# A change to a kernel

A Trainium2 kernel in Tile. Each change is traced through the code before it is run; then its result is given, and at the end why.

## The inputs

From the reference program:

~~~python
D_MODEL = 1024
BATCH = 1
SEQ = 512
DEPTH = 1
CHUNK = 64
EPS = 1e-6
ATT_HEADS = 16
ATT_KV_HEADS = 2
HEAD_DIM = 64
ATT_GROUP = ATT_HEADS // ATT_KV_HEADS
ATT_WIDTH = ATT_HEADS * HEAD_DIM
KV_WIDTH = ATT_KV_HEADS * HEAD_DIM
WINDOW = 128
WINDOW_CHUNKS = WINDOW // CHUNK
KEY_BLOCK = (WINDOW_CHUNKS + 1) * CHUNK
ROPE_DIM = HEAD_DIM // 4
ROPE_THETA = 500000.0
SG_BLOCK = 128
SG_GROUPS = 8
SG_WIDTH = 1024
SG_GROUP_WIDTH = SG_WIDTH // SG_GROUPS
N_BRANCHES = 2
IN_SIZES = [ATT_WIDTH, KV_WIDTH, KV_WIDTH, ATT_WIDTH,
            SG_WIDTH, SG_WIDTH, SG_WIDTH,
            N_BRANCHES * D_MODEL]
IN_WIDTH = int(sum(IN_SIZES))
IN_SPLITS = [int(s) for s in np.cumsum(IN_SIZES)[:-1]]
N_META = 16
D_MIX = D_MODEL
D_POOL = D_MIX // 4
POOL_WINDOWS = (2, 4, 8, 16)
POOL_GROUPS = len(POOL_WINDOWS)
POOL_GW = D_POOL // POOL_GROUPS
D_CONV = D_MIX // 4
CONV_K = 31
D_RNN = D_MIX - D_POOL - D_CONV
RG_HEADS = 8
RG_HD = D_RNN // RG_HEADS
RG_CONV_K = 4
RG_C = 8.0
def setup_inputs(seed=0):
    out = dict(first_inputs(seed))
    for name, value in second_inputs(seed + 1).items():
        if name != "x":
            out[name + "_2"] = value
    return out
def setup_inputs(seed=0):
    import zlib
    import numpy as np
    out = dict(_drawn_inputs(seed))
    spreads = {}
    factors = {'b_merge': 23.925,
     'att_sinks': 48.332,
     'sg_ln_g': 8.0,
     'sg_ln_b': 40.453,
     'convb_dw_b_2': 5.869,
     'convb_ln_g_2': 3.67,
     'convb_ln_b_2': 8.0,
     'rg_b_a_2': 62.499,
     'rg_b_x_2': 42.084,
     'sg_b': 3.02}
    for name, (base, spread) in spreads.items():
        noise = np.random.default_rng([zlib.crc32(name.encode()), seed]).standard_normal(out[name].shape)
        drawn = base * np.exp(spread * noise) if base else spread * noise
        out[name] = __import__('jax').numpy.asarray(drawn.astype(out[name].dtype))
    for name, factor in factors.items():
        out[name] = (out[name] * factor).astype(out[name].dtype)
    return out
~~~

## The kernel

This version passes the check below. Parts that the changes do not touch are left out, as marked.

~~~python
from collections import deque
from contextlib import ExitStack
import numpy as np
import concourse.bass as bass
import concourse.tile as tile
from concourse import mybir
from concourse.masks import make_identity
from concourse._compat import with_exitstack
F32 = mybir.dt.float32
F32R = mybir.dt.float32r
AF = mybir.ActivationFunctionType
ALU = mybir.AluOpType
AX = mybir.AxisListType
PSUM = bass.MemoryType.PSUM
EPS = 1e-6
S = 512
D = 1024
NM = 16
T2 = S + NM
NEG = -1e30
C_BM, C_PS, C_DW, C_DB, C_LG, C_LB, C_RW, C_RB, C_BA, C_BX, C_LAM, C_N = (
    0, 16, 18, 80, 82, 84, 86, 102, 106, 110, 114, 118)
class Weights:
    def __init__(self, nc, pool, chunks):
        self.nc, self.pool, self.chunks = nc, pool, chunks
        self.raw_free = deque(["r0", "r1"])
        self.sets = deque([(pool, "w0"), (pool, "w1")])
        self.raw = {}
        self.ready = {}
        self.retired = set()
        self.n_dma = self.n_split = self.n_get = 0
    def load(self, most=9):
        while self.n_dma < len(self.chunks) and self.raw_free and self.n_dma < most + self.n_get:
            ap, a, b = self.chunks[self.n_dma]
            tag = self.raw_free.popleft()
            t = self.pool.tile([128, a, b], F32, tag=tag, name="raw")
            self.nc.sync.dma_start(out=t, in_=ap)
            self.raw[self.n_dma] = (t, tag)
            self.n_dma += 1
    def split(self):
        nc = self.nc
        _, a, b = self.chunks[self.n_split]
        raw, rtag = self.raw.pop(self.n_split)
        pool, tag = self.sets.popleft()
        t = pool.tile([128, 2, a, b], F32R, tag=tag, name="wsp")
        h = a // 2
        for s in (slice(0, h), slice(h, a)):
            nc.scalar.activation(out=t[:, 0, s, :], in_=raw[:, s, :], func=AF.Copy)
            nc.vector.tensor_tensor(out=t[:, 1, s, :], in0=raw[:, s, :],
                                    in1=t[:, 0, s, :].bitcast(F32), op=ALU.subtract)
        self.raw_free.append(rtag)
        self.ready[self.n_split] = (t, (pool, tag))
        self.n_split += 1
    def pump(self):
        self.load()
        if self.n_split < self.n_dma and self.sets and self.n_split < self.n_get + 3:
            self.split()
            self.load()
    def get(self):
        while self.n_split <= self.n_get:
            self.load()
            self.split()
        i = self.n_get
        self.n_get += 1
        t, key = self.ready.pop(i)
        return t, key
    def release(self, key):
        if key[1] not in self.retired:
            self.sets.append(key)
    def lend(self, tag):
        self.retired.discard(tag)
        self.sets.append((self.pool, tag))
    def retire(self, tag):
        self.retired.add(tag)
        self.sets = deque(k for k in self.sets if k[1] != tag)
@with_exitstack
def two_blocks_kernel(ctx: ExitStack, tc: tile.TileContext, d, out):
    nc = tc.nc
    ctx.enter_context(tc.manual_schedule())
    cp = ctx.enter_context(tc.tile_pool(name="cp", bufs=1))
    sp = ctx.enter_context(tc.tile_pool(name="sp", bufs=1))
    gbp = ctx.enter_context(tc.tile_pool(name="gbp", bufs=2))
    pp = ctx.enter_context(tc.tile_pool(name="pp", bufs=2))
    tfp = ctx.enter_context(tc.tile_pool(name="tfp", bufs=2))
    trp = ctx.enter_context(tc.tile_pool(name="trp", bufs=1))
    sm = ctx.enter_context(tc.tile_pool(name="sm", bufs=4))
    pm = ctx.enter_context(tc.tile_pool(name="pm", bufs=4, space=PSUM))
    pt = ctx.enter_context(tc.tile_pool(name="pt", bufs=2, space=PSUM))
    def slot(i, shape, dt, name):
        return sp.tile(shape, dt, tag=f"S{i}", name=name)
    def bank(shape=(128, 512)):
        return pm.tile(list(shape), F32, tag="mm", name="mm")
    def bank2(shape):
        return pt.tile(list(shape), F32, tag="t2", name="t2")
    act = nc.scalar.activation
    tt = nc.vector.tensor_tensor
    ts = nc.vector.tensor_scalar
    stt = nc.vector.scalar_tensor_tensor
    mm = nc.tensor.matmul
    def f32(ap):
        return ap.bitcast(F32)
    w_in, w_in2 = d["w_in"], d["w_in_2"]
    def ca(w, c, r=0):
        return (w[r:r + 1024, c:c + 256].rearrange("(k p) n -> p k n", p=128), 8, 256)
    def cb(w, c, r=0):
        return [(w[r + 512 * h:r + 512 * h + 512, c:c + 512].rearrange("(k p) n -> p k n", p=128), 4, 512)
                for h in range(2)]
# ... lines 108 to 119 left out
    def c_up(q):
        return [ca(d["w_up_2"], 1024 * q + 256 * i) for i in range(4)]
    def c_dn(q):
        return cb(d["w_down_2"], 0, 1024 * q) + cb(d["w_down_2"], 512, 1024 * q)
    chunks += c_up(0) + c_up(1) + c_dn(0) + c_up(2) + c_dn(1) + c_up(3) + c_dn(2) + c_dn(3)
    W = Weights(nc, sp, chunks)
    pending = []
    now = [0]
    auto = [True]
    def later(fn, n=1, prio=1):
        pending.append((now[0] + n, prio, len(pending), fn))
    def tick():
        now[0] += 1
        due = sorted((e for e in pending if e[0] <= now[0]), key=lambda e: (e[0], e[1], e[2]))
        for e in due:
            pending.remove(e)
        for e in due:
            e[3]()
        if auto[0]:
            W.pump()
    load = nc.sync.dma_start
    xt = slot(2, [128, 4, 1024], F32, "xt")
    for t in range(2):
        load(out=xt[:, t, :], in_=d["x"][t * 128:(t + 1) * 128, :])
    g1 = gbp.tile([128, 1024], F32, tag="gb", name="g1")
    load(out=g1, in_=d["norm_g"].partition_broadcast(128))
    W.load(1)
    for t in range(2, 4):
        load(out=xt[:, t, :], in_=d["x"][t * 128:(t + 1) * 128, :])
    ident = cp.tile([128, 128], F32, name="ident")
    make_identity(nc, ident)
    cols = cp.tile([128, C_N], F32, name="cols")
    cs = gbp.tile([128, 2, 512], F32, tag="gb", name="cs")
    permf = tfp.tile([128, 512], F32, tag="tf", name="permf")
    maskf = pp.tile([128, 1024], F32, tag="p", name="maskf")
    ind = cp.tile([128, 128], F32, name="ind")
    sink = cp.tile([128, 16], F32, name="sink")
    load(out=permf[:, 0:128], in_=d["perm"])
    load(out=cs, in_=d["rope"].rearrange("a p n -> p a n"))
    load(out=maskf[64:66, :], in_=d["maskk"])
    load(out=ind[64:66, :], in_=d["ind"])
# ... lines 161 to 163 left out
    nsink = cp.tile([128, 16], F32, name="nsink")
    nh = cp.tile([128, 1], F32, name="nh")
    nc.gpsimd.memset(nh, -0.5)
    perm = cp.tile([128, 128], F32R, name="perm")
    def rstd_of(ss, n, scale=1.0 / D):
        ms = sm.tile([128, 1], F32, tag="ms", name="ms")
        ts(out=ms[:n], in0=ss, scalar1=scale, scalar2=EPS, op0=ALU.mult, op1=ALU.add)
        rs = sm.tile([128, 1], F32, tag="rs", name="rs")
        nc.gpsimd.tensor_tensor(out=rs[:n], in0=ms[:n], in1=nh[:n], op=ALU.pow)
        return rs
    def rms(x, n, g, dst, junk):
        ss = sm.tile([128, 1], F32, tag="ss", name="ss")
        act(out=junk, in_=x, func=AF.Square, accum_out=ss[:n])
        rs = rstd_of(ss[:n], n)
        stt(out=dst, in0=x, scalar=rs[:n], in1=g[:n], op0=ALU.mult, op1=ALU.mult)
    def tr8(nat, n, hi, lo, c0):
        t2 = bank2([128, 8, 128])
        for k in range(8):
            nc.tensor.transpose(t2[:, k, 0:n], nat[0:n, k * 128:(k + 1) * 128], ident[0:n, 0:n])
        act(out=hi[:, :, c0:c0 + n], in_=t2[:, :, 0:n], func=AF.Copy)
        tt(out=lo[:, :, c0:c0 + n], in0=t2[:, :, 0:n], in1=f32(hi[:, :, c0:c0 + n]), op=ALU.subtract)
    def split2(hi, lo, src, scale=None):
        if scale is None:
            act(out=hi, in_=src, func=AF.Copy)
            tt(out=lo, in0=src, in1=f32(hi), op=ALU.subtract)
        else:
            act(out=hi, in_=src, func=AF.Copy, scale=scale)
            stt(out=lo, in0=src, scalar=scale, in1=f32(hi), op0=ALU.mult, op1=ALU.subtract)
    def mmT(parts, w, m, xh, xl, nk=8, mid=True):
        c = slice(m * 128, m * 128 + 128)
        for k in range(nk):
            for ps, s in parts:
                mm(ps, w[:, 0, k, c], xh[:, k, s], start=(k == 0), stop=False)
                mm(ps, w[:, 0, k, c], xl[:, k, s], start=False, stop=False)
            if mid and k == nk * 3 // 4 - 1:
                tick()
        for k in range(nk):
            for ps, s in parts:
                mm(ps, w[:, 1, k, c], xh[:, k, s], start=False, stop=(k == nk - 1))
    def mmN(ps, w, k0, xh, xl, t, start, stop, nk=4, kk=None):
        c = slice(t * 128, t * 128 + 128)
        ks = list(range(nk)) if kk is None else kk
        for i, k in enumerate(ks):
            mm(ps, xh[:, k0 + k, c], w[:, 0, k, :], start=start and i == 0, stop=False)
            mm(ps, xl[:, k0 + k, c], w[:, 0, k, :], start=False, stop=False)
            mm(ps, xh[:, k0 + k, c], w[:, 1, k, :], start=False, stop=stop and i == len(ks) - 1)
    full = slice(0, 512)
    hT = slot(0, [128, 8, 512], F32R, "hTh"), slot(1, [128, 8, 512], F32R, "hTl")
    for t in range(4):
        rms(xt[:, t, :], 128, g1, xt[:, t, :], slot(3, [128, 1024], F32, "junk"))
    W.pump()
    for t in range(4):
        tr8(xt[:, t, :], 128, hT[0], hT[1], t * 128)
    nc.vector.tensor_copy(perm, permf[:, 0:128])
    ts(out=nsink, in0=sink, scalar1=-1.0, scalar2=None, op0=ALU.mult)
    kt = slot(4, [128, 4096], F32R, "kt")
    KH = kt[:, 0:2048].rearrange("p (g m k) -> p g m k", g=2, m=4)
    KS = kt[:, 2048:3072].rearrange("p (g k) -> p g k", g=2)
    pTl = kt[:, 3072:4096].rearrange("p (b n) -> p b n", b=2)
    vt = slot(7, [128, 4096], F32R, "vt")
    VP = vt[:, 0:3072].rearrange("p (l m g c) -> p l m g c", l=2, m=4, g=2)
    pTh = vt[:, 3072:4096].rearrange("p (b n) -> p b n", b=2)
    for g in range(2):
        nc.vector.tensor_copy(KH[64:66, g, :, :], maskf[64:66, :].rearrange("p (m k) -> p m k", m=4))
    zero = cp.tile([128, 64], F32, name="zero")
    nc.gpsimd.memset(zero, 0.0)
    for c in (0, 128):
        nc.gpsimd.tensor_copy(VP[:, :, :, :, c:c + 64].rearrange("p l m g c -> p (l m g) c"),
                              zero.unsqueeze(1).to_broadcast([128, 16, 64]))
    aT = slot(2, [128, 8, 512], F32, "aT")
    uT = slot(3, [128, 8, 512], F32, "uT")
    hs = {}
    hst = [slot(5 + i, [128, 4, 2, 512], F32R, "hs") for i in range(2)]
    for i in range(2):
        nc.vector.tensor_copy(hst[i][64:66, :, 0, :].rearrange("p s (m q) -> p s m q", m=4),
                              ind[64:66, :].unsqueeze(1).unsqueeze(1).to_broadcast([2, 4, 4, 128]))
    def rope(ps, done):
        qh = trp.tile([128, T2], F32R, tag="qh", name="qh")
        ql = trp.tile([128, T2], F32R, tag="ql", name="ql")
        t1 = tfp.tile([128, 512], F32, tag="tf", name="t1")
        split2(qh[:, full], ql[:, full], ps)
        tt(out=t1, in0=ps, in1=cs[:, 0, :], op=ALU.mult)
        def rot():
            p2 = bank()
            mm(p2, perm, qh[:, full], start=True, stop=False)
            mm(p2, perm, ql[:, full], start=False, stop=True)
            t2 = tfp.tile([128, 512], F32, tag="tf", name="t2")
            tt(out=t2, in0=p2, in1=cs[:, 1, :], op=ALU.mult)
            tt(out=t1, in0=t1, in1=t2, op=ALU.add)
            done(t1)
        later(rot, 2)
    def k_done(t1):
        for g in range(2):
            src = t1[g * 64:g * 64 + 64, :]
            own = KS[g * 64:g * 64 + 64, g, :]
            act(out=own, in_=src, func=AF.Copy)
            if g == 0:
                act(out=KS[64:128, 0, :], in_=src, func=AF.Copy)
        for g in range(2):
            src = t1[g * 64:g * 64 + 64, :]
            own = KS[g * 64:g * 64 + 64, g, :]
            tt(out=KS[0:64, g, :], in0=src, in1=f32(own), op=ALU.subtract)
            act(out=KH[0:64, g, 1:4, 0:128], in_=src[:, 0:384].rearrange("p (m k) -> p m k", m=3), func=AF.Copy)
            act(out=KH[0:64, g, 1:4, 128:256], in_=src[:, 128:512].rearrange("p (m k) -> p m k", m=3), func=AF.Copy)
            act(out=KH[0:64, g, 0, :], in_=src[:, 0:256], func=AF.Copy)
    def q_done(j):
        Q, jj = divmod(j, 2)
        def f(t1):
            h = hs[Q] = hst[Q % 2]
            for par in range(2):
                s = 2 * jj + par
                src = t1[par * 64:par * 64 + 64, :]
                act(out=h[0:64, s, :, :], in_=src.unsqueeze(1).to_broadcast([64, 2, 512]), func=AF.Copy)
                if par:
                    act(out=h[64:128, s, 1, :], in_=src, func=AF.Copy)
                own = h[par * 64:par * 64 + 64, s, 1, :]
                tt(out=h[64:128, s, 1, :], in0=src, in1=f32(own), op=ALU.subtract)
        return f
    def v_tile(ps):
        t1 = tfp.tile([128, 512], F32, tag="tf", name="vT")
        act(out=t1, in_=ps, func=AF.Copy)
        def f():
            p2 = bank([128, 4, 2, 64])
            for m in range(4):
                nc.tensor.transpose(p2[:, m, :, :].rearrange("p g c -> p (g c)"),
                                    t1[:, m * 128:m * 128 + 128], ident)
            split2(VP[:, 0, :, :, 64:128], VP[:, 1, :, :, 64:128], p2)
        later(f, 2)
    def score(Q, m):
        g, h = Q // 2, hs[Q]
        q = slice(m * 128, m * 128 + 128)
        k0 = max(m - 1, 0)
        sc = bank2([128, 4, 256])
        for s in range(4):
            mm(sc[:, s, :], h[0:66, s, 0, q], KH[0:66, g, m, :], start=True, stop=False)
            mm(sc[:, s, :], h[:, s, 1, q], KS[:, g, k0 * 128:k0 * 128 + 256], start=False, stop=True)
        mx = sm.tile([128, 4], F32, tag="mx", name="mx")
        nc.vector.tensor_reduce(out=mx, in_=sc, axis=AX.X, op=ALU.max)
        neg = sm.tile([128, 4], F32, tag="neg", name="neg")
        stt(out=neg, in0=mx, scalar=-0.125, in1=nsink[:, 4 * Q:4 * Q + 4], op0=ALU.mult, op1=ALU.min)
        dsk = sm.tile([128, 4], F32, tag="dsk", name="dsk")
        tt(out=dsk, in0=sink[:, 4 * Q:4 * Q + 4], in1=neg, op=ALU.add)
        p = pp.tile([128, 4, 256], F32, tag="p", name="p")
        den = sm.tile([128, 4], F32, tag="den", name="den")
        es = sm.tile([128, 4], F32, tag="es", name="es")
        nk = 256 if m else 128
        for s in range(4):
            act(out=p[:, s, 0:nk], in_=sc[:, s, 0:nk], func=AF.Exp, scale=0.125, bias=neg[:, s:s + 1],
                accum_out=den[:, s:s + 1])
        act(out=es, in_=dsk, func=AF.Exp)
        tt(out=den, in0=den, in1=es, op=ALU.add)
        rd = sm.tile([128, 4], F32, tag="rd", name="rd")
        nc.vector.reciprocal(out=rd, in_=den)
        for s in range(4):
            ts(out=p[:, s, 0:nk], in0=p[:, s, 0:nk], scalar1=rd[:, s:s + 1], scalar2=None, op0=ALU.mult)
        later(lambda: probT(Q, m, p), 3)
    def probT(Q, m, p):
        nb = 2 if m else 1
        t2 = bank2([128, 2, 512])
        for b in range(nb):
            for s in range(4):
                o = ((s % 2) * 2 + s // 2) * 128
                nc.tensor.transpose(t2[:, b, o:o + 128], p[:, s, b * 128:b * 128 + 128], ident)
        for b in range(nb):
            split2(pTh[:, b, :], pTl[:, b, :], t2[:, b, :])
        later(lambda: pv(Q, m), 2, 0)
    def pv(Q, m):
        g = Q // 2
        k0 = max(m - 1, 0)
        nb = 2 if m else 1
        ps = bank()[:, 0:256]
        n = 6 * nb
        i = 0
        for b in range(nb):
            for par in range(2):
                vs_ = slice(64 - 64 * par, 192 - 64 * par)
                r = slice(par * 256, par * 256 + 256)
                for vl, pr in ((0, pTh), (0, pTl), (1, pTh)):
                    mm(ps, VP[:, vl, k0 + b, g, vs_], pr[:, b, r], start=(i == 0), stop=(i == n - 1))
                    i += 1
        act(out=aT[:, 2 * Q:2 * Q + 2, m * 128:m * 128 + 128],
            in_=ps.rearrange("p (j q) -> p j q", j=2), func=AF.Copy)
    halves = (slice(0, 256), slice(256, 512))
    def projT(w, m, hv=False):
        ps = bank()
        if hv:
            for s in halves:
                mmT([(ps[:, s], s)], w, m, hT[0], hT[1], mid=(s is halves[1]))
        else:
            mmT([(ps, full)], w, m, hT[0], hT[1])
        return ps
    cur = {}
    def unit_q(j):
        if j % 2 == 0:
            cur["w"] = W.get()
        rope(projT(cur["w"][0], j % 2), q_done(j))
        if j % 2:
            W.release(cur["w"][1])
    def unit_u(j):
        if j % 2 == 0:
            cur["w"] = W.get()
        ps = projT(cur["w"][0], j % 2)
        act(out=uT[:, j, :], in_=ps, func=AF.Copy)
        if j % 2:
            W.release(cur["w"][1])
    w, key = W.get()
    rope(projT(w, 0, True), k_done)
    tick()
    v_tile(projT(w, 1))
    W.release(key)
    tick()
    unit_q(0)
    tick()
    unit_q(1)
    tick()
    lam = cols[:, C_LAM:C_LAM + 4]
    sv = cp.tile([128, 8, 4], F32, name="sv")
    nl, e_, z_, z2, po, spl, ncl, cl = (sv[:, i, :] for i in range(8))
    ts(out=nl, in0=lam, scalar1=-1.0, scalar2=None, op0=ALU.mult)
    tt(out=e_, in0=lam, in1=nl, op=ALU.max)
    act(out=e_, in_=e_, func=AF.Exp, scale=-1.0)
    ts(out=z_, in0=e_, scalar1=2.0, scalar2=None, op0=ALU.add)
    nc.vector.reciprocal(out=z_, in_=z_)
    tt(out=z_, in0=z_, in1=e_, op=ALU.mult)
    tt(out=z2, in0=z_, in1=z_, op=ALU.mult)
    ts(out=po, in0=z2, scalar1=1.0 / 19, scalar2=1.0 / 17, op0=ALU.mult, op1=ALU.add)
    for c in (15, 13, 11, 9, 7, 5, 3, 1):
        tt(out=po, in0=po, in1=z2, op=ALU.mult)
        ts(out=po, in0=po, scalar1=1.0 / c, scalar2=None, op0=ALU.add)
    tt(out=po, in0=po, in1=z_, op=ALU.mult)
    ts(out=spl, in0=nl, scalar1=0.0, scalar2=None, op0=ALU.max)
    stt(out=spl, in0=po, scalar=2.0, in1=spl, op0=ALU.mult, op1=ALU.add)
    ts(out=ncl, in0=spl, scalar1=8.0, scalar2=None, op0=ALU.mult)
    ts(out=cl, in0=spl, scalar1=-8.0, scalar2=None, op0=ALU.mult)
# ... lines 398 to 401 left out
    def unit_v(t):
# ... lines 403 to 405 left out
        (w0, k0), (w1, k1) = vp["w"]
        ps = bank()
        mmN(ps, w0, 0, hT[0], hT[1], t, True, False)
        tick()
        mmN(ps, w1, 4, hT[0], hT[1], t, False, True)
        act(out=vp["vg"][:, t, 0:512], in_=ps, func=AF.Copy)
        if t == 3:
            W.release(k0)
            W.release(k1)
    Uq, Uu, Uv = (lambda f: [lambda j=j: f(j) for j in range(8)])(unit_q), \
        (lambda f: [lambda j=j: f(j) for j in range(8)])(unit_u), \
        (lambda f: [lambda j=j: f(j) for j in range(4)])(unit_v)
    fill = Uq[2:4] + Uu[2:4] + Uq[4:6] + Uu[4:6] + Uq[6:8] + Uu[6:8] + Uv
    auto[0] = False
    for Q in range(4):
        for m in range(4):
            score(Q, m)
            W.pump()
            fill.pop(0)()
            tick()
    W.lend("S6")
    auto[0] = True
    gA = gbp.tile([128, 1024], F32, tag="gb", name="gA")
    nc.sync.dma_start(out=gA, in_=d["sg_ln_g"].partition_broadcast(128))
    gB = gbp.tile([128, 1024], F32, tag="gb", name="gB")
    nc.sync.dma_start(out=gB, in_=d["sg_ln_b"].partition_broadcast(128))
    vg = vp["vg"]
    swn = pp.tile([128, 8, 128], F32, tag="p", name="swn")
    nc.sync.dma_start(out=swn, in_=d["sg_w"].rearrange("g i j -> i g j"))
    def ln(t):
        st = sm.tile([128, 2, 6], F32, tag="st", name="st")
        for h in range(2):
            nc.vector.bn_stats(out=st[:, h, :], in_=vg[:, t, h * 512:h * 512 + 512])
        mv = sm.tile([128, 2], F32, tag="mv", name="mv")
        nc.vector.bn_aggr(out=mv, in_=st)
        rs = rstd_of(mv[:, 1:2], 128, 1.0)
        stt(out=vg[:, t, :], in0=vg[:, t, :], scalar=mv[:, 0:1], in1=gA, op0=ALU.subtract, op1=ALU.mult)
        stt(out=vg[:, t, :], in0=vg[:, t, :], scalar=rs, in1=gB, op0=ALU.mult, op1=ALU.add)
    w0, k0 = W.get()
    pss = []
    for t in range(4):
        pss.append(bank())
        mmN(pss[t], w0, 0, hT[0], hT[1], t, True, False)
        act(out=vg[:, t, 0:512], in_=vg[:, t, 0:512], func=AF.Gelu)
        tick()
    W.release(k0)
    w1, k1 = W.get()
    for t in range(4):
        mmN(pss[t], w1, 4, hT[0], hT[1], t, False, True)
        act(out=vg[:, t, 512:1024], in_=pss[t], func=AF.Gelu)
        later(lambda t=t: ln(t))
        tick()
    W.release(k1)
# ... lines 459 to 463 left out
    def sg_wT():
        t2 = bank2([128, 8, 128])
        for g in range(8):
            nc.tensor.transpose(t2[:, g, :], swn[:, g, :], ident)
        act(out=swT[0:64, :, :], in_=t2[0:64, :, :], func=AF.Copy)
        act(out=swT[64:128, :, 64:128], in_=t2[64:128, :, 64:128], func=AF.Copy)
        nc.gpsimd.memset(swT[64:128, :, 0:64], 0.0)
    later(sg_wT, 2)
    for m in range(8):
        act(out=uT[:, m, :], in_=uT[:, m, :], func=AF.Gelu)
    for m in range(8):
        if m % 2 == 0:
            w, key = W.get()
        ps = projT(w, m % 2)
        z = tfp.tile([128, 512], F32, tag="tf", name="zs")
        act(out=z, in_=ps, func=AF.Silu)
        tt(out=uT[:, m, :], in0=uT[:, m, :], in1=z, op=ALU.mult)
# ... lines 481 to 483 left out
    def mix(g):
        ps = bank()
        for n in range(4):
            mm(ps[:, n * 128:n * 128 + 128], vg[:, n, g * 128:g * 128 + 128], swT[:, g, :],
               start=True, stop=True)
        t1 = tfp.tile([128, 512], F32, tag="tf", name="mx")
        tt(out=t1.rearrange("p (n i) -> p n i", n=4), in0=ps.rearrange("p (n i) -> p n i", n=4),
           in1=sgb[:, g, :].unsqueeze(1).to_broadcast([128, 4, 128]), op=ALU.add)
        tt(out=uT[:, g, :], in0=uT[:, g, :], in1=t1, op=ALU.mult)
    ah = slot(4, [128, 8, 512], F32R, "ah")
    al = slot(6, [128, 8, 512], F32R, "al")
    for m in range(8):
        if m % 2 == 0:
            w, key = W.get()
        ps = projT(w, m % 2)
        z = tfp.tile([128, 512], F32, tag="tf", name="za")
        act(out=z, in_=ps, func=AF.Silu)
        tt(out=aT[:, m, :], in0=aT[:, m, :], in1=z, op=ALU.mult)
        split2(ah[:, m, :], al[:, m, :], aT[:, m, :])
        if m % 2:
            W.release(key)
# ... lines 505 to 507 left out
    for m in range(16):
        if m % 2 == 0:
            w, key = W.get()
        ps = projT(w, m % 2)
        act(out=gT[m // 8][:, m % 8, :], in_=ps, func=AF.Sigmoid, bias=cols[:, C_BM + m:C_BM + m + 1])
        if m % 2:
# ... lines 514 to 519 left out
    for m in range(8):
        if m % 2 == 0:
            w, key = W.get()
        ps = bank()
        mmT([(ps, full)], w, m % 2, ah, al)
        tt(out=gT[0][:, m, :], in0=gT[0][:, m, :], in1=ps, op=ALU.mult)
        split2(sh[:, m, :], sl[:, m, :], uT[:, m, :])
        if m % 2:
            W.release(key)
        tick()
    gA = gbp.tile([128, 1024], F32, tag="gb", name="gF")
    nc.sync.dma_start(out=gA, in_=d["final_g"].partition_broadcast(128))
    gB = gbp.tile([128, 1024], F32, tag="gb", name="gM")
# ... lines 533 to 536 left out
    for m in range(8):
        if m % 2 == 0:
            w, key = W.get()
        ps = bank()
        mmT([(ps, full)], w, m % 2, sh, sl)
        y = tfp.tile([128, 512], F32, tag="tf", name="y")
        tt(out=y, in0=gT[1][:, m, :], in1=ps, op=ALU.mult)
        tt(out=y, in0=gT[0][:, m, :], in1=y, op=ALU.add)
        split2(yh[:, m, :], yl[:, m, :], y)
        if m % 2:
            W.release(key)
        tick()
    rt = slot(5, [128, 4096], F32, "rawsm")
    sw = slot(7, [128, 2, 1792], F32R, "sw")
    nc.vector.memset(rt[:, 512:1792], 0.0)
    nc.sync.dma_start(out=rt[:, 0:512].rearrange("p (k n) -> p k n", k=2),
                        in_=d["convb_pw_w_2"].rearrange("(k p) n -> p k n", p=128))
# ... lines 554 to 561 left out
    def two_phase(xh, xl, evict):
        pss = []
        w0, k0 = W.get()
        for t in range(4):
            pss.append(bank())
            mmN(pss[t], w0, 0, xh, xl, t, True, False)
            tick()
        W.release(k0)
        w1, k1 = W.get()
        for t in range(4):
            mmN(pss[t], w1, 4, xh, xl, t, False, True)
            evict(t, 0, pss[t])
            tick()
# ... lines 575 to 577 left out
        for t in range(4):
            ps = bank()
            mmN(ps, w0, 0, xh, xl, t, True, False)
            tick()
            mmN(ps, w1, 4, xh, xl, t, False, True)
            evict(t, 1, ps)
            if t == 3:
# ... lines 585 to 588 left out
    natm = pp.tile([128, 1024], F32, tag="p", name="natm")
    def meta():
        rms(mt[0:NM, :], NM, gB, natm[0:NM, :], rt2[0:NM, :])
        tr8(natm, NM, u2[0], u2[1], 0)
        act(out=sw[:, 0, :], in_=rt[:, 0:1792], func=AF.Copy)
        tt(out=sw[:, 1, :], in0=rt[:, 0:1792], in1=f32(sw[:, 0, :]), op=ALU.subtract)
    later(meta, 4)
    def ev_o(t, half, ps):
        c = slice(half * 512, half * 512 + 512)
        tt(out=h[:, t, c], in0=h[:, t, c], in1=ps, op=ALU.add)
        if half:
            nat = pp.tile([128, 1024], F32, tag="p", name="nat")
            rms(h[:, t, :], 128, gA, h[:, t, :], nat)
            rms(h[:, t, :], 128, gB, nat, nat)
            later(lambda: tr8(nat, 128, u2[0], u2[1], NM + t * 128), 5)
    two_phase(yh, yl, ev_o)
    W.retire("S3")
    W.retire("S3")
    A = slice(0, NM + 256)
    B = slice(NM + 256, T2)
    R = slice(NM, T2)
# ... lines 610 to 613 left out
    nc.gpsimd.memset(glu[:, :, 0:16], 0.0)
    taps = deque()
    def tap(j, hf, k):
        src = glu[:, j, 2 + k + hf * 256:2 + k + hf * 256 + 256]
        dst = acc[:, j, halves[hf]]
        wk = cols[:, C_DW + 31 * j + k:C_DW + 31 * j + k + 1]
        if k == 0:
            ts(out=dst, in0=src, scalar1=wk, scalar2=cols[:, C_DB + j:C_DB + j + 1], op0=ALU.mult, op1=ALU.add)
        else:
            stt(out=dst, in0=src, scalar=wk, in1=dst, op0=ALU.mult, op1=ALU.add)
    for hf in range(2):
        for j in range(2):
            for k in range(31):
                taps.append((j, hf, k))
    def conv(n):
        for _ in range(min(n, len(taps))):
            tap(*taps.popleft())
    def proj2(w, m):
        t2 = bank2([128, 2, 512])
        mmT([(t2[:, 0, 0:272], A), (t2[:, 1, 0:256], B)], w, m, u2[0], u2[1])
        return t2
    wg = W.get(), W.get()
    for s in (A, B):
        n = s.stop - s.start
        for i in range(4):
            ps = bank()[:, 0:n]
            m = i % 2
            mmT([(ps, s)], wg[i // 2][0], m, u2[0], u2[1], mid=False)
            if i < 2:
                act(out=sg[:, m, s], in_=ps, func=AF.Sigmoid)
            else:
                tt(out=glu[:, m, 16 + s.start:16 + s.stop], in0=ps, in1=sg[:, m, s], op=ALU.mult)
            if s is B:
                conv(6)
            tick()
# ... lines 649 to 654 left out
    r0 = slot(6, [128, 2, 4, T2], F32, "r0")
    xc, ra = r0[:, 0], r0[:, 1]
    for j in range(4):
        if j % 2 == 0:
            w, key = W.get()
        t2 = proj2(w, j % 2)
        for i, s in ((0, A), (1, B)):
            n = s.stop - s.start
            act(out=cx[:, j, 4 + s.start:4 + s.stop], in_=t2[:, i, 0:n], func=AF.Copy)
            act(out=xc[:, j, s], in_=t2[:, i, 0:n], func=AF.Identity,
                scale=cols[:, C_RW + 4 * j + 3:C_RW + 4 * j + 4], bias=cols[:, C_RB + j:C_RB + j + 1])
        conv(7)
        for k in range(3):
            stt(out=xc[:, j, :], in0=cx[:, j, 1 + k:1 + k + T2],
                scalar=cols[:, C_RW + 4 * j + k:C_RW + 4 * j + k + 1], in1=xc[:, j, :],
                op0=ALU.mult, op1=ALU.add)
        if j % 2:
            W.release(key)
# ... lines 673 to 675 left out
    def g_split(j):
        xh = trp.tile([128, T2], F32R, tag="qh", name="xh")
        xl = trp.tile([128, T2], F32R, tag="ql", name="xl")
        split2(xh, xl, xc[:, j, :])
        later(lambda: g_mm(j, xh, xl))
    def g_mm(j, xh, xl):
        for c0, cb_, dst in ((512, C_BA, ra), (1024, C_BX, ri)):
            c = slice(c0 + j * 128, c0 + j * 128 + 128)
            t2 = bank2([128, 2, 512])
            for i, s in ((0, A), (1, B)):
                ps = t2[:, i, 0:s.stop - s.start]
                mm(ps, sw[:, 0, c], xh[:, s], start=True, stop=False)
                mm(ps, sw[:, 0, c], xl[:, s], start=False, stop=False)
                mm(ps, sw[:, 1, c], xh[:, s], start=False, stop=True)
                act(out=dst[:, j, s], in_=ps, func=AF.Sigmoid, bias=cols[:, cb_ + j:cb_ + j + 1])
        if j < 3:
            g_split(j + 1)
        else:
            later(rg1)
    def rg1():
        for j in range(4):
            act(out=rm[:, j, :], in_=ra[:, j, :], func=AF.Tanh, scale=ncl[:, j:j + 1])
            act(out=ra[:, j, :], in_=ra[:, j, :], func=AF.Exp, scale=cl[:, j:j + 1])
        for j in (0, 2):
            c = slice(j, j + 2)
            tt(out=ri[:, c, :], in0=ri[:, c, :], in1=xc[:, c, :], op=ALU.mult)
            act(out=xc[:, c, :], in_=ra[:, c, :], func=AF.Square)
            stt(out=rm[:, c, :], in0=xc[:, c, :], scalar=1.0, in1=rm[:, c, :], op0=ALU.add, op1=ALU.mult)
        later(rg2, 2)
    def rg2():
        for j in (0, 2):
            c = slice(j, j + 2)
            act(out=rm[:, c, :], in_=rm[:, c, :], func=AF.Sqrt)
            tt(out=ri[:, c, :], in0=ri[:, c, :], in1=rm[:, c, :], op=ALU.mult)
            for i in (j, j + 1):
                nc.vector.tensor_tensor_scan(out=xc[:, i, :], data0=ra[:, i, :], data1=ri[:, i, :], initial=0.0,
                                             op0=ALU.mult, op1=ALU.add)
    g_split(0)
    cg = []
    for jj in range(2):
        w, key = W.get()
        c = pp.tile([128, 2, 512], F32, tag="p", name="cg")
        cg.append(c)
        for m in range(2):
            ps = bank()
            mmT([(ps, R)], w, m, u2[0], u2[1])
            act(out=c[:, m, :], in_=ps, func=AF.Copy)
            conv(8)
            tick()
# ... lines 725 to 727 left out
    for m in range(2):
        t2 = proj2(w, m)
        for i, s in ((0, A), (1, B)):
            act(out=ppl[:, m, s], in_=t2[:, i, 0:s.stop - s.start], func=AF.Copy)
        if m == 0:
            for j in range(4):
                g = cg[j // 2][:, j % 2, :]
                act(out=g, in_=g, func=AF.Gelu_apprx_tanh)
        else:
            y2 += [slot(0, [128, 8, 512], F32R, "y2h"), slot(1, [128, 8, 512], F32R, "y2l")]
            for j in range(4):
                g = cg[j // 2][:, j % 2, :]
                tt(out=g, in0=g, in1=xc[:, j, R], op=ALU.mult)
                split2(y2[0][:, 4 + j, :], y2[1][:, 4 + j, :], g)
        tick()
    W.release(key)
    def win(dst, src, n, lo_):
        tt(out=dst[:, lo_:T2], in0=src[:, lo_:T2], in1=src[:, lo_ - n:T2 - n], op=ALU.add)
    wa, wb = sg[:, 0, :], sg[:, 1, :]
    def pool_sum(m):
# ... lines 748 to 755 left out
        xh = trp.tile([128, T2], F32R, tag="qh", name="ph")
        xl = trp.tile([128, T2], F32R, tag="ql", name="pl")
        o = tfp.tile([128, 512], F32, tag="tf", name="pooled")
        for e, (s, n) in enumerate(two):
            p0 = slice(64 * e, 64 * e + 64)
            stt(out=o[p0, :], in0=s[p0, R], scalar=1.0 / n, in1=u[p0, R], op0=ALU.mult, op1=ALU.subtract)
        split2(xh[:, full], xl[:, full], o)
        later(lambda: pool_mm(m, xh, xl))
    def pool_mm(m, xh, xl):
        ps = bank()
        c = slice(1536 + m * 128, 1536 + m * 128 + 128)
        mm(ps, sw[:, 0, c], xh[:, full], start=True, stop=False)
        mm(ps, sw[:, 0, c], xl[:, full], start=False, stop=False)
        mm(ps, sw[:, 1, c], xh[:, full], start=False, stop=True)
        split2(y2[0][:, m, :], y2[1][:, m, :], ps, cols[:, C_PS + m:C_PS + m + 1])
    W.lend("S6")
    gA = gbp.tile([128, 1024], F32, tag="gb", name="gL")
    nc.sync.dma_start(out=gA, in_=d["mlp_norm_g_2"].partition_broadcast(128))
    gB = gbp.tile([128, 1024], F32, tag="gb", name="gE")
    nc.sync.dma_start(out=gB, in_=d["final_norm_g_2"].partition_broadcast(128))
    def mm_out(t2, w, k0, t, start, stop):
        c = slice(t * 128, t * 128 + 128)
        for hf in range(2):
            o = t2[:, hf, :]
            n = slice(hf * 512, hf * 512 + 512)
            for k in range(2):
                mm(o, y2[0][:, k0 + k, c], w[:, 0, k, n], start=start and k == 0, stop=False)
                mm(o, y2[1][:, k0 + k, c], w[:, 0, k, n], start=False, stop=False)
                mm(o, y2[0][:, k0 + k, c], w[:, 1, k, n], start=False, stop=stop and k == 1)
    def ln_back(hf, t, xn):
        t2 = cvp[hf]
        for j in range(2):
            nc.tensor.transpose(t2[:, j, t * 128:t * 128 + 128], xn[:, j * 128:j * 128 + 128], ident)
        if t == 1:
            xh = trp.tile([128, 2, 256], F32R, tag="qh", name="sh")
            xl = trp.tile([128, 2, 256], F32R, tag="ql", name="sl")
            for j in range(2):
                a = acc[:, j, halves[hf]]
                act(out=a, in_=t2[:, j, :], func=AF.Silu, scale=cols[:, C_LG + j:C_LG + j + 1],
                    bias=cols[:, C_LB + j:C_LB + j + 1])
                split2(xh[:, j, :], xl[:, j, :], a)
            later(lambda: pw(hf, xh, xl))
    cvp = {}
    def ln_t(hf, t):
        if t == 0:
            cvp[hf] = bank([128, 2, 256])
        pn = bank()[:, 0:256]
        o = hf * 256 + t * 128
        for j in range(2):
            nc.tensor.transpose(pn[:, j * 128:j * 128 + 128], acc[:, j, o:o + 128], ident)
        st = sm.tile([128, 6], F32, tag="st1", name="st1")
        nc.vector.bn_stats(out=st, in_=pn)
        mv = sm.tile([128, 2], F32, tag="mv", name="mv")
        nc.vector.bn_aggr(out=mv, in_=st)
        rs = rstd_of(mv[:, 1:2], 128, 1.0)
        xn = tfp.tile([128, 512], F32, tag="tf", name="xn")[:, 0:256]
        ts(out=xn, in0=pn, scalar1=mv[:, 0:1], scalar2=rs, op0=ALU.subtract, op1=ALU.mult)
        later(lambda: ln_back(hf, t, xn))
    def pw(hf, xh, xl):
        for m in range(2):
            ps = bank()[:, 0:256]
            i = 0
            for j in range(2):
                c = slice(j * 256 + m * 128, j * 256 + m * 128 + 128)
                for wl, x_ in ((0, xh), (0, xl), (1, xh)):
                    mm(ps, sw[:, wl, c], x_[:, j, :], start=(i == 0), stop=(i == 5))
                    i += 1
            split2(y2[0][:, 2 + m, halves[hf]], y2[1][:, 2 + m, halves[hf]], ps)
# ... lines 824 to 827 left out
        t2 = bank2([128, 2, 512])
# ... lines 829 to 839 left out
        tt(out=h[:, t, :], in0=h[:, t, :], in1=t2.rearrange("p a n -> p (a n)"), op=ALU.add)
# ... lines 841 to 850 left out
    def last(t):
        t2 = bank2([128, 2, 512])
        mm_out(t2, wd, 2, t, True, True)
        tt(out=h[:, t, :], in0=h[:, t, :], in1=t2.rearrange("p a n -> p (a n)"), op=ALU.add)
        nat = pp.tile([128, 1024], F32, tag="p", name="nat")
        rms(h[:, t, :], 128, gA, nat, nat)
        return nat
# ... lines 858 to 874 left out
    def up(q):
        fT[q] = tuple(slot(i, [128, 8, 512], F32R, "f") for i in fslots[q])
        fh, fl = fT[q]
        def fin(m, ps):
            r = tfp.tile([128, 512], F32, tag="tf", name="r")
            act(out=r, in_=ps, func=AF.Relu)
            act(out=fh[:, m, :], in_=r, func=AF.Square)
            tt(out=r, in0=r, in1=r, op=ALU.mult)
            tt(out=fl[:, m, :], in0=r, in1=f32(fh[:, m, :]), op=ALU.subtract)
# ... lines 884 to 906 left out
    def down(q):
        fh, fl = fT.pop(q)
        def ev(t, half, ps):
            c = slice(half * 512, half * 512 + 512)
            tt(out=h[:, t, c], in0=h[:, t, c], in1=ps, op=ALU.add)
            if q == 3 and half:
                nat = pp.tile([128, 1024], F32, tag="p", name="nat")
                rms(h[:, t, :], 128, gB, h[:, t, :], nat)
                nc.sync.dma_start(out=out[t * 128:(t + 1) * 128, :], in_=h[:, t, :])
        two_phase(fh, fl, ev)
# ... lines 917 to 929 left out
    rope = np.zeros((2, 128, S), f)
    rope[0] = 1.0
# ... lines 932 to 951 left out
def _cols(a):
    def c(v, n):
        return v.reshape(n, 128).T
    parts = [c(a["b_merge"][0], 16), c(a["pool_scale_2"][0], 2),
             a["convb_dw_w_2"][0].reshape(31, 2, 128).transpose(2, 1, 0).reshape(128, 62),
             c(a["convb_dw_b_2"][0], 2), c(a["convb_ln_g_2"][0], 2), c(a["convb_ln_b_2"][0], 2),
             a["rg_conv_w_2"][0].reshape(4, 4, 128).transpose(2, 1, 0).reshape(128, 16),
             c(a["rg_conv_b_2"][0], 4), c(a["rg_b_a_2"][0], 4), c(a["rg_b_x_2"][0], 4),
             c(a["rg_lambda_2"][0], 4)]
    return np.ascontiguousarray(np.concatenate(parts, axis=1))
_WHOLE = ["x", "norm_g", "w_in", "att_sinks", "sg_w", "sg_b", "sg_ln_g", "sg_ln_b", "w_att_out", "w_sg_out",
          "w_o", "w_in_2", "pool_w_2", "convb_pw_w_2", "rg_w_a_2", "rg_w_x_2", "w_out_2", "mix_norm_g_2",
          "mlp_norm_g_2", "w_up_2", "w_down_2"]
_PLAIN = ["final_g", "meta_tokens_2", "final_norm_g_2"]
def kernel(**inputs):
# ... lines 967 to 976 left out
    for n, v in arrays.items():
        v = np.ascontiguousarray(v)
        feed[f"in_{n}_dram"] = v
        d[n] = nc.dram_tensor(f"in_{n}_dram", v.shape, mybir.dt.from_np(v.dtype), kind="ExternalInput").ap()
    out = nc.dram_tensor("out_0_dram", (1, S, D), F32, kind="ExternalOutput").ap()
# ... lines 982 to 986 left out
~~~

## The check

Each version is built for the chip and then run in the instruction-level simulator with its race detector on. The run must end, and the outputs must be finite and agree with the reference within bounds. A version can fail by a data race, a semaphore race, a deadlock, NaN or inf, wrong values, a read of memory that it has not written, or a refusal by the build. The simulator fills memory that was never written with NaN and refuses most reads of bytes that still belong to an earlier tile. Tile gives a tile its slot at its first write; tiles of one tag take their slots in the order in which the code first writes them, while other ready work may be reordered; a deadlock over slots is found when the kernel is built.

## Change 1, to the kernel above

~~~diff
--- before.py
+++ after.py
@@ -28,6 +28,7 @@
         self.raw = {}
         self.ready = {}
         self.retired = set()
+        self.lows = deque()
         self.n_dma = self.n_split = self.n_get = 0
     def load(self, most=9):
         while self.n_dma < len(self.chunks) and self.raw_free and self.n_dma < most + self.n_get:
@@ -44,13 +45,20 @@
         pool, tag = self.sets.popleft()
         t = pool.tile([128, 2, a, b], F32R, tag=tag, name="wsp")
         h = a // 2
-        for s in (slice(0, h), slice(h, a)):
+        parts = (slice(0, h), slice(h, a))
+        for s in parts:
             nc.scalar.activation(out=t[:, 0, s, :], in_=raw[:, s, :], func=AF.Copy)
-            nc.vector.tensor_tensor(out=t[:, 1, s, :], in0=raw[:, s, :],
-                                    in1=t[:, 0, s, :].bitcast(F32), op=ALU.subtract)
-        self.raw_free.append(rtag)
+        def low():
+            for s in parts:
+                nc.vector.tensor_tensor(out=t[:, 1, s, :], in0=raw[:, s, :],
+                                        in1=t[:, 0, s, :].bitcast(F32), op=ALU.subtract)
+            self.raw_free.append(rtag)
+        self.lows.append(low)
         self.ready[self.n_split] = (t, (pool, tag))
         self.n_split += 1
+    def flush(self):
+        while self.lows:
+            self.lows.popleft()()
     def pump(self):
         self.load()
         if self.n_split < self.n_dma and self.sets and self.n_split < self.n_get + 3:
@@ -58,8 +66,10 @@
             self.load()
     def get(self):
         while self.n_split <= self.n_get:
+            self.flush()
             self.load()
             self.split()
+        self.flush()
         i = self.n_get
         self.n_get += 1
         t, key = self.ready.pop(i)
@@ -135,6 +145,7 @@
             pending.remove(e)
         for e in due:
             e[3]()
+        W.flush()
         if auto[0]:
             W.pump()
     load = nc.sync.dma_start
@@ -209,11 +220,18 @@
             mm(ps, xh[:, k0 + k, c], w[:, 1, k, :], start=False, stop=stop and i == len(ks) - 1)
     full = slice(0, 512)
     hT = slot(0, [128, 8, 512], F32R, "hTh"), slot(1, [128, 8, 512], F32R, "hTl")
-    for t in range(4):
+    def h_norm(t):
         rms(xt[:, t, :], 128, g1, xt[:, t, :], slot(3, [128, 1024], F32, "junk"))
-    W.pump()
-    for t in range(4):
+    def h_tr(t):
         tr8(xt[:, t, :], 128, hT[0], hT[1], t * 128)
+    h_norm(0)
+    h_norm(1)
+    h_tr(0)
+    h_tr(1)
+    W.split()
+    W.flush()
+    h_norm(2)
+    h_norm(3)
     nc.vector.tensor_copy(perm, permf[:, 0:128])
     ts(out=nsink, in0=sink, scalar1=-1.0, scalar2=None, op0=ALU.mult)
     kt = slot(4, [128, 4096], F32R, "kt")
@@ -241,31 +259,31 @@
         qh = trp.tile([128, T2], F32R, tag="qh", name="qh")
         ql = trp.tile([128, T2], F32R, tag="ql", name="ql")
         t1 = tfp.tile([128, 512], F32, tag="tf", name="t1")
-        split2(qh[:, full], ql[:, full], ps)
+        act(out=qh[:, full], in_=ps, func=AF.Copy)
         tt(out=t1, in0=ps, in1=cs[:, 0, :], op=ALU.mult)
+        tt(out=ql[:, full], in0=ps, in1=f32(qh[:, full]), op=ALU.subtract)
         def rot():
             p2 = bank()
             mm(p2, perm, qh[:, full], start=True, stop=False)
             mm(p2, perm, ql[:, full], start=False, stop=True)
-            t2 = tfp.tile([128, 512], F32, tag="tf", name="t2")
-            tt(out=t2, in0=p2, in1=cs[:, 1, :], op=ALU.mult)
-            tt(out=t1, in0=t1, in1=t2, op=ALU.add)
-            done(t1)
-        later(rot, 2)
+            tt(out=p2, in0=p2, in1=cs[:, 1, :], op=ALU.mult)
+            tt(out=t1, in0=t1, in1=p2, op=ALU.add)
+            later(lambda: done(t1), 1, 2)
+        later(rot, 2, 2)
     def k_done(t1):
         for g in range(2):
             src = t1[g * 64:g * 64 + 64, :]
-            own = KS[g * 64:g * 64 + 64, g, :]
-            act(out=own, in_=src, func=AF.Copy)
+            act(out=KS[g * 64:g * 64 + 64, g, :], in_=src, func=AF.Copy)
             if g == 0:
                 act(out=KS[64:128, 0, :], in_=src, func=AF.Copy)
-        for g in range(2):
-            src = t1[g * 64:g * 64 + 64, :]
-            own = KS[g * 64:g * 64 + 64, g, :]
-            tt(out=KS[0:64, g, :], in0=src, in1=f32(own), op=ALU.subtract)
             act(out=KH[0:64, g, 1:4, 0:128], in_=src[:, 0:384].rearrange("p (m k) -> p m k", m=3), func=AF.Copy)
             act(out=KH[0:64, g, 1:4, 128:256], in_=src[:, 128:512].rearrange("p (m k) -> p m k", m=3), func=AF.Copy)
             act(out=KH[0:64, g, 0, :], in_=src[:, 0:256], func=AF.Copy)
+        def low():
+            for g in range(2):
+                r = slice(g * 64, g * 64 + 64)
+                tt(out=KS[0:64, g, :], in0=t1[r, :], in1=f32(KS[r, g, :]), op=ALU.subtract)
+        later(low, 1, 2)
     def q_done(j):
         Q, jj = divmod(j, 2)
         def f(t1):
@@ -276,8 +294,12 @@
                 act(out=h[0:64, s, :, :], in_=src.unsqueeze(1).to_broadcast([64, 2, 512]), func=AF.Copy)
                 if par:
                     act(out=h[64:128, s, 1, :], in_=src, func=AF.Copy)
-                own = h[par * 64:par * 64 + 64, s, 1, :]
-                tt(out=h[64:128, s, 1, :], in0=src, in1=f32(own), op=ALU.subtract)
+            def low():
+                for par in range(2):
+                    s = 2 * jj + par
+                    r = slice(par * 64, par * 64 + 64)
+                    tt(out=h[64:128, s, 1, :], in0=t1[r, :], in1=f32(h[r, s, 1, :]), op=ALU.subtract)
+            later(low, 1, 2)
         return f
     def v_tile(ps):
         t1 = tfp.tile([128, 512], F32, tag="tf", name="vT")
@@ -311,12 +333,15 @@
             act(out=p[:, s, 0:nk], in_=sc[:, s, 0:nk], func=AF.Exp, scale=0.125, bias=neg[:, s:s + 1],
                 accum_out=den[:, s:s + 1])
         act(out=es, in_=dsk, func=AF.Exp)
+        later(lambda: norm(Q, m, p, den, es))
+    def norm(Q, m, p, den, es):
+        nk = 256 if m else 128
         tt(out=den, in0=den, in1=es, op=ALU.add)
         rd = sm.tile([128, 4], F32, tag="rd", name="rd")
         nc.vector.reciprocal(out=rd, in_=den)
         for s in range(4):
             ts(out=p[:, s, 0:nk], in0=p[:, s, 0:nk], scalar1=rd[:, s:s + 1], scalar2=None, op0=ALU.mult)
-        later(lambda: probT(Q, m, p), 3)
+        later(lambda: probT(Q, m, p), 2)
     def probT(Q, m, p):
         nb = 2 if m else 1
         t2 = bank2([128, 2, 512])
@@ -325,8 +350,12 @@
                 o = ((s % 2) * 2 + s // 2) * 128
                 nc.tensor.transpose(t2[:, b, o:o + 128], p[:, s, b * 128:b * 128 + 128], ident)
         for b in range(nb):
-            split2(pTh[:, b, :], pTl[:, b, :], t2[:, b, :])
-        later(lambda: pv(Q, m), 2, 0)
+            act(out=pTh[:, b, :], in_=t2[:, b, :], func=AF.Copy)
+        def low():
+            for b in range(nb):
+                tt(out=pTl[:, b, :], in0=t2[:, b, :], in1=f32(pTh[:, b, :]), op=ALU.subtract)
+            later(lambda: pv(Q, m), 1, 0)
+        later(low)
     def pv(Q, m):
         g = Q // 2
         k0 = max(m - 1, 0)
@@ -367,9 +396,18 @@
         if j % 2:
             W.release(cur["w"][1])
     w, key = W.get()
-    rope(projT(w, 0, True), k_done)
-    tick()
-    v_tile(projT(w, 1))
+    pk, pv_ = bank(), bank()
+    for s in halves:
+        mmT([(pk[:, s], s)], w, 0, hT[0], hT[1], mid=False)
+        if s is halves[0]:
+            h_tr(2)
+            h_tr(3)
+            W.pump()
+        else:
+            rope(pk, k_done)
+            tick()
+        mmT([(pv_[:, s], s)], w, 1, hT[0], hT[1], mid=False)
+    v_tile(pv_)
     W.release(key)
     tick()
     unit_q(0)
~~~

### Trace

1. The hunks in order.
- `Weights.__init__`, `split`, `flush`, `get`: the low-half subtract and `self.raw_free.append(rtag)` move into closures in `lows`. Tags r0, r1, w0, w1 and lent sets.
- `tick`: `W.flush()` before `W.pump()`.
- Start: `h_norm`/`h_tr` split, explicit `W.split()`. Slots S0 to S3, PSUM tag t2.
- `rope`, `k_done`, `q_done`: product left in PSUM `p2`, `done` one tick later, lows one tick later again. Tags tf, qh, ql, mm; tiles `kt`, `hst`.
- `score`/`norm`, `probT`: normalisation and `pTl` deferred. Tags p, den, es, t2.
- K and V projections: `pk, pv_`, interleaved halves.

2. Weights: can a matmul read `t[:, 1]` before its low is issued? The tile leaves only through `get`, which ends its loop with `self.flush()` before `self.ready.pop(i)`. Closed.
Can `split` find no raw? In `get` each trip runs flush (tag returned), load, split. `pump` guards with `self.n_split < self.n_dma`. The explicit `W.split()` follows `W.load(1)`, which made `n_dma` 1. A raw tag is reused only after `low` appends it, so no new raw write precedes the old raw's last read in code. Each `pump` is preceded by a flush, in the same or previous `tick` or, at the start, in `W.get()`, so at most one low is normally pending; splits keep their former pace.

3. First trips. `h_norm(0..1)`, `h_tr(0..1)` fill hT columns 0:256. Chunk 0 is split and flushed, then `h_norm(2..3)`. `W.get()` finds `n_split` 1 and returns it. In the loop, s=0:256 runs K then `h_tr(2)`, `h_tr(3)`, pump (loads chunk 2, splits 1), then V on 0:256. The second trip reads 256:512, written by the two `h_tr` calls above. xt in S2 has its last read in `h_tr(3)`; aT, in the same slot, is first written in `pv`. S3's junk tiles end before uT's first write in `unit_u`.

4. PSUM in `pk`: the second half's `start` clears the bits of the whole bank. Does that harm the first half? The Trainium skill's PSUM page says only bits are cleared, not data, and the first half had finished all its k steps, so nothing more is accumulated there. The same holds for `pv_`. First writes come in order pk, pv_. `tr8` uses the other PSUM tag.

5. `tt(out=p2, in0=p2, in1=cs[:, 1, :])`: one PSUM tensor input and an fp32 output to PSUM, both legal on VectorE. The next add reads p2 as its only PSUM input. The transform in place is elementwise at the same addresses.

6. Tick counts, `now` 0 at K's rope. K: `rot` at 2, `k_done` at 3, low at 4. V: `v_tile` at 1, `f` at 3. q0: rope at 3 after the mid tick, rot 5, done 6, low 7. q1: rope at 5, rot 7, done 8, low 9. At the end of `unit_q(1)`'s tick `now` is 6. Does score(0,0) then read q1 unwritten? Lines 398 to 401 are left out. In the earlier version q1's rot was also still due after this point (rope at 7, rot at 9, `now` 8), and the first score reads it. `fill` starts at `Uu[2:4]`, so units u0 and u1 must run before the loop; each has a mid tick in `mmT`. With a tick after each, as elsewhere, `now` reaches 10, past q1's low at 9. The suspicion closes on that inference rather than on a printed line.

7. Loop: trip i starts at 10+2i. A q unit of trip i ropes at 11+2i, rot 13+2i, done 14+2i, low 15+2i, which is trip i+2's mid tick. Heads for Q=1 (trips 0, 1): last low in trip 3, first score in trip 4. Q=2 (trips 4, 5): trip 7 against 8. Q=3 (trips 8, 9): trip 11 against 12. `hst[0]` is rewritten by Q=2 at the end of trip 5, after Q=0's scores in 0 to 3; `hst[1]` likewise at the end of trip 9, after 4 to 7. qh/ql have one slot: q3's rope at 13 follows q2's rot in that trip's mid tick.

8. tf has two slots and t1 now lives longer. Tiles: permf, K, V, q0, q1. q0's first write is at `now` 3 on VectorE; K's low, also on VectorE, comes at 4. If slots rotated strictly, permf 0, K 1, V 0, q0 1, would q0 wait for a K read queued behind it? That would be a deadlock. V's last read is `f`'s transposes at 3, before q0, so one slot is free, and Tile allocates from a pool of free slots. The unchanged code bears this out: after the loop `pss[0..2]` are held, trip 15's `pv` takes the fourth mm bank in the third tick, then `pss[3]` is written while `pss[0]` is still open. Strict rotation would hand trip 15's `pv` the bank that `pss[0]` holds. So q0 takes V's slot; q1 at 5 takes K's (released after 4). Then q0 (to 7) and q1 (to 9) are both live and q2 comes at 11; in the loop at most two are live: q2's low runs in trip 2's mid tick, and the next tf tile is q4 in trip 4.

9. Low operands. K: g=0 reads and rewrites KS[0:64, 0]; g=1 reads KS[64:128, 1] and t1[64:128], writes KS[0:64, 1]. The hi copy KS[64:128, 0] survives. q: par 0 reads rows 0:64 and writes 64:128; par 1 is in place on 64:128. The two SBUF inputs start in one quadrant each time. Plane 0's indicator rows 64:66 stay untouched.

10. `norm` runs at 11+2i, `probT` at 13+2i as before (1+2 instead of 3), its low at 14+2i, `pv` at 15+2i with priority 0. At 15+2i `pv(i)` precedes `probT(i+1)`, which rewrites pTh; `pTl` is rewritten only at 16+2i. `p` spans two trips with two buffers: p of trip i is last read in trip i+1's mid tick, before score i+2. `t2` is held from mid tick to end tick, with only mm banks used between. den and es have four buffers. After the loop (`now` 42) swn takes p of trip 14, read at 41; the last probT, low and pv fall at 43, 44, 45, inside the `pss` ticks.

11. Names: closures bind `t`, `raw`, `rtag`, `parts`, `t1`, `h`, `jj`, `t2`, `nb` per call. `W` exists before `tick` is defined. cs in gb is last read by q7's rot in trip 10, before gA. Partly hidden `unit_v`, `two_phase` and `ln_t` are untouched; their weights pass through `get`.

12. Weighing: no printed read runs before its write, and every moved read keeps its slot. The riskiest new access is q0's `t1` write while K's t1 still awaits its low; V's finished reads in `f` (tick 3) free the other tf slot before it. The hidden ticks at 398 to 401 are the second risk. The forecast is that the version passes.

Verdict before the run: it passes the check (chance of passing: 84 in 100).

### Result

The version passed the check.

## Why change 1 passed

A near version deadlocked:

~~~text
DeadlockException: Deadlock detected!
Tile t2_483 (needed by I-484, InstTensorTensor from kernel.py::270) is waiting for a slot of tag 'tf' of pool 'tfp' (bufs=2); all of that tag's slots are held by t1_386, t1_425.
Tile raw_623 (needed by I-624, InstDMACopy from kernel.py::38) is waiting for a slot of tag 'r0' of pool 'sp' (bufs=1); all of that tag's slots are held by raw_370.
If the tiles on a line above must be live at the same time, raise bufs= for their tag or give some of them another tag.
  line 1021, in kernel: with tile.TileContext(nc) as tc:
~~~

From that version to this one:

~~~diff
--- before.py
+++ after.py
@@ -267,7 +267,6 @@
             mm(p2, perm, qh[:, full], start=True, stop=False)
             mm(p2, perm, ql[:, full], start=False, stop=True)
-            t2 = tfp.tile([128, 512], F32, tag="tf", name="t2")
-            tt(out=t2, in0=p2, in1=cs[:, 1, :], op=ALU.mult)
-            tt(out=t1, in0=t1, in1=t2, op=ALU.add)
+            tt(out=p2, in0=p2, in1=cs[:, 1, :], op=ALU.mult)
+            tt(out=t1, in0=t1, in1=p2, op=ALU.add)
             later(lambda: done(t1), 1, 2)
         later(rot, 2, 2)
~~~

The tight place is tag `tf` of `tfp`, with `bufs=2`. `later(lambda: done(t1), 1, 2)` and the further `later(low, 1, 2)` keep each head's `t1` live until two ticks after `rot`. q0 ropes at 3 and its low comes at 7; q1 ropes at 5 and its `rot` is also due at 7. Both entries carry priority 2 and the index `len(pending)` was 1 when each was added. The stable sort therefore keeps list order, with q1's `rot` first.

At that point q0's and q1's `t1` hold both slots. The near version then writes a third `tf` tile, `t2`, on VectorE ahead of q0's low, whose read would free a slot. The message says this: `t2_483` waits, slots held by `t1_386, t1_425`; likely the q0 and q1 tiles, since K's low ran at 4 and V's tile is named `vT`. `raw_623` waiting on `raw_370` is likely a consequence, a raw low queued behind the stuck VectorE write.

`tt(out=p2, in0=p2, in1=cs[:, 1, :], op=ALU.mult)` keeps the product in the PSUM bank, so `rot` asks for no `tf` slot. The deciding rule, two slots per tag, comes from the code and the message.

On a chip. No chip run of this version is shown, and a pass in the simulator leaves that open.

The trace in hindsight. The forecast was right. Step 8 decided it: q0's tile live to 7, q1's to 9, and no third `tf` tile before q2 at 11; that count stands. Two details are false as written, and neither changes the verdict: step 6 says that `fill` starts at `Uu[2:4]`, but it starts at `Uq[2:4]`, and only its u units start at `Uu[2:4]`, which is all that the inference about u0 and u1 needs; step 11 lists `ln_t` as partly hidden with weights from `get`, but `ln_t` is printed whole and takes no weights. Step 5 checked the in-place product only for operand legality and did not tie it to the `tf` slot that it saves; step 12 named K against q0 as the riskiest access, whereas the near version's message points likely to q0 against q1. Step 6, and the loop clock of steps 7, 8 and 10 that starts from its 10, rested on an inference about the left-out lines before `unit_v`. The pass settles the doubt there about the first score, and the slot-pool doubt in step 8.

To carry over. When a change defers the last read of a pooled tile, list the tiles of that tag live at each tick, and check whether a callback that runs before the deferred read first writes another tile of the tag, ties in the callback order included.
